# One hybrid mLSTM, short-convolution and gated-FFN decoder layer for prompt and samples

A Trainium2 kernel in raw Bass, and a series of changes to it. Each change is traced through the code, then its result is given.

The sync engine streams weight units into a ring of four slots, `w_raw`, with `load` waiting on `lo_done` before a slot is refilled. ScalarE copies each unit to `w_hi`, the vector engine forms the remainder in `w_lo`, and the tensor engine runs three matmuls per weight tile (high by high, high by low, low by high) into one of four PSUM banks. A loop over heads does the input projection, the mLSTM and the short convolution; an output-projection loop adds the residual through `x2s`; then the up-projection, gating and down-projection run in `CH` = 2 chunks. Each of the three RMS norms takes a ScalarE square root, a vector reciprocal and one Newton step in `refine`. Engines are ordered only by counted semaphores, and many buffers share bytes of `region` through a cursor that is rewound.

## The inputs

The reference program's inputs, by name, type and shape:

~~~text
x_prompt: float32 [1, 256, 2048]
x_sample: float32 [8, 1, 2048]
state_mlstm_C: float32 [1, 8, 8, 128, 256]
state_mlstm_n: float32 [1, 8, 8, 128]
state_mlstm_m: float32 [1, 8, 8]
state_shortconv: float32 [1, 8, 2, 2048]
state_ffnconv: float32 [1, 8, 2, 11264]
meta_tokens: float32 [16, 2048]
norm1_g: float32 [1, 2048]
w_in: float32 [1, 2048, 16400]
b_if: float32 [1, 16]
w_shortconv: float32 [1, 3, 2048]
w_out: float32 [1, 2048, 2048]
norm2_g: float32 [1, 2048]
w_up: float32 [1, 2048, 11264]
w_ffconv: float32 [1, 3, 11264]
w_down: float32 [1, 5632, 2048]
norm_f_g: float32 [2048]
~~~

## The kernel

This version passes the check below. Parts that the changes do not touch are left out, as marked.

~~~python
import numpy as np
import concourse.bass as bass
from concourse import mybir
from contextlib import ExitStack
def hybrid_decoder_step(nc, ins, outs, scratch_rows, scratch_v):
    f32, f32r = mybir.dt.float32, mybir.dt.float32r
    ALU, ACT = mybir.AluOpType, mybir.ActivationFunctionType
    (x_prompt, x_sample, state_C, state_n, state_m, state_sconv, state_fconv, meta, norm1_g,
     w_in, b_if, w_sconv, w_out, norm2_g, w_up, w_fconv, w_down, norm_f_g) = ins
    (y_prompt, y_sample, p_C, p_n, p_m, p_sconv, p_fconv,
     s_C, s_n, s_m, s_sconv, s_fconv) = outs
    P = 128
    D = w_in.shape[1]
    NMETA = meta.shape[0]
    SEQ = x_prompt.shape[1]
    NS = x_sample.shape[0]
    H = state_C.shape[2]
    DK, DV = state_C.shape[3], state_C.shape[4]
    DFF = w_down.shape[1]
    EPS = 1e-6
    KSCALE = DK ** -0.5
    KT = D // P
    FT = DFF // P
    TP = NMETA + SEQ
    NT = TP + NS
    CW = w_sconv.shape[1]
    C0 = NMETA - 2 * (CW - 1)
    M0 = NMETA - (CW - 1)
    NC_ = NT - C0
    NM = NT - M0
    PM = TP - M0
    NF = NT - NMETA
    T2 = TP - 2 * P
    TL = NT - 2 * P
    NLAST = CW - 1 + NS
    OU, OC, OB = 0, D, 2 * D
    OQ = 3 * D
    OK = OQ + H * DK
    OV = OK + H * DK
    OO = OV + H * DV
    OIF = OO + H * DV
    OGA = OIF + 2 * H
    OGB = OGA + D
    KU = 8
    RING = 4
    HST = 15
    CH = 2
    FC = FT // CH
    DOWN_UNITS = ((0, 8), (8, 8), (16, FC - 16))
    HEAD_U = 32
    U_B = H * HEAD_U
    U_C = U_B + 2 * KT
    U_CH = 4 * FC + 3 * KT
    S_B = U_B // 2
    S_C = S_B + KT
    S_CH = 2 * FC + KT
    U_END = U_C + CH * U_CH
    R_EM, R_DEC, R_W, R_ES, RW = PM, 2 * PM, 2 * PM + NS, 2 * PM + 2 * NS, 2 * PM + 3 * NS
# ... lines 59 to 61 left out
    WG = W2 + T2
    WN = WG + 3
    ctx = ExitStack()
    with ctx:
        def sb(name, shape, dt=f32):
            return ctx.enter_context(nc.sbuf_tensor(name, shape, dt))
        def sem(name):
            return ctx.enter_context(nc.semaphore(name))
# ... lines 70 to 90 left out
        REGION = (nc.sbuf_usable_end - base - 64) // 32 * 32
        sb("region", [P, REGION // 4])
        cursor = [0]
        def at(name, shape, dt=f32):
            size = int(np.prod(shape[1:])) * 4
            size = (size + 31) // 32 * 32
            t = nc.alloc_sbuf_tensor_at(name, shape, dt, offset=base + cursor[0])
            cursor[0] += size
            assert cursor[0] <= REGION, (name, cursor[0])
            return t
# ... lines 101 to 146 left out
        n_rows = at("n_rows", [NS * H, P])
        gw = at("gw", [P, KT, 2 * H])
        gwg = at("gwg", [P, KT, 2 * H])
        b_row = at("b_row", [P, 2 * H])
        ssq = at("ssq", [P, 3])
        rms = at("rms", [P, 3])
        msq = at("msq", [P, 3])
        rtok = at("rtok", [P, 3])
        assert cursor[0] <= 2 * KT * NM * 4
        cursor[0] = 2 * KT * NM * 4
        fc_rows = at("fc_rows", [P, 11, P])
        fct = at("fct", [P, NS, CW - 1, 2 * FT])
        tmp_f = at("tmp_f", [P, 2 * FT, NS])
# ... lines 160 to 183 left out
        sqs = at("sqs", [P, NM])
        cursor_co = cursor[0]
        co = at("co", [KT, NLAST, P])
        no = at("no", [NS * H, P])
        pno = at("pno", [H, P])
        rm2 = at("rm2", [P, NM])
        rt2 = at("rt2", [P, NM])
        zs = at("zs", [P, 2, NM])
        cz = at("cz", [P, 2, NF])
        sg = at("sg", [P, NF])
        gg = at("gg", [P, NF])
        hid = at("hid", [P, NF])
        x3 = at("x3", [P, 2, NF])
        xg3 = at("xg3", [P, 2, NF])
        rf = at("rf", [P, 3])
        rfm = at("rfm", [P, 3])
        rfr = at("rfr", [P, 3])
        hh_b = cursor[0]
        cursor[0] = 0
        hl = at("hl", [P, FC, NF], f32r)
        cursor[0] = hh_b
        hh = at("hh", [P, FC, NF], f32r)
        yt = at("yt", [P, 2, D])
        cursor[0] = FC * NF * 4
        ys = at("ys", [NS, D])
        cursor[0] = cursor_co
        uo = at("uo", [2 * FT, NLAST, P])
        bank = [ctx.enter_context(nc.psum_tensor(f"strip{i}", [P, 512], f32)) for i in range(RING)]
        aux = [ctx.enter_context(nc.psum_tensor(f"aux{i}", [P, 512], f32)) for i in range(4)]
# ... lines 213 to 246 left out
        sig_a, sig_o, sig_b = sem("sig_a"), sem("sig_o"), sem("sig_b")
        sq_done, acc_done, x2g_step, acc_clear = (
            sem("sq_done"), sem("acc_done"), sem("x2g_step"), sem("acc_clear"))
        last_turned, last_copied, r2_spread, r2_step, r2_root = (
            sem("last_turned"), sem("last_copied"), sem("r2_spread"), sem("r2_step"), sem("r2_root"))
        fconv_step, sig_f, gg_done, hid_done, hid_split = (
            sem("fconv_step"), sem("sig_f"), sem("gg_done"), sem("hid_done"), sem("hid_split"))
        x3_step, y_turned, y_copied, ssqf_done, rf_step, rf_root, y_done = (
            sem("x3_step"), sem("y_turned"), sem("y_copied"), sem("ssqf_done"), sem("rf_step"),
            sem("rf_root"), sem("y_done"))
        up_turned, up_copied = sem("up_turned"), sem("up_copied")
        last_stored, moved, stored = sem("last_stored"), sem("moved"), sem("stored")
        block = ctx.enter_context(nc.Block())
        def used(u):
            return u + 1 + RING
        def out_of(s):
            return s + 1 + RING
        def col(c, j):
            return vecs[:, bass.ds(c * KT + j, 1)]
        @block.sync
        def _(sp):
            x_t = [(0, 0, NMETA, meta), (0, NMETA, P, x_prompt[0, 0:P - NMETA, :]),
                   (1, 0, P, x_prompt[0, P - NMETA:2 * P - NMETA, :]),
                   (2, 0, T2, x_prompt[0, 2 * P - NMETA:SEQ, :]),
                   (2, T2, TL, x_sample[:, 0, :])]
            for h in range(2):
                for j, a, b, src in x_t:
                    c = slice(h * D // 2, (h + 1) * D // 2)
                    sp.dma_start(x_tok[a:b, j, c], src[:, c]).then_inc(x_in[h], 16)
            sp.sem_inc(lo_done, RING)
            def load(u, slot, src, kk):
                sp.wait_ge(lo_done, u + 1)
                sp.dma_start(w_raw[:, slot, 0:kk * P].rearrange("p (k n) -> p k n", k=kk),
                             src).then_inc(unit_landed[slot], 16)
            w_in_v = w_in[0].rearrange("(k p) n -> p k n", p=P)
            w_out_v = w_out[0].rearrange("(k p) n -> p k n", p=P)
            w_up_v = w_up[0].rearrange("(k p) n -> p k n", p=P)
            w_down_v = w_down[0].rearrange("(k p) n -> p k n", p=P)
            def load_strip(u, i, view, c):
                for h in range(2):
                    load(u + h, (i + h) % RING, view[:, h * KU:(h + 1) * KU, bass.ds(c, P)], KU)
            def front(n):
                for s, c in enumerate((OQ + n * DK, OK + n * DK, OV + n * DV, OV + n * DV + P)):
                    load_strip(n * HEAD_U + 2 * s, 2 * s, w_in_v, c)
            def back(n):
                for jj in range(2):
                    for s, o in enumerate((OU, OC, OB, OGA, OO, OGB)):
                        load_strip(n * HEAD_U + 8 + 12 * jj + 2 * s, 2 * s, w_in_v, n * DV + o + jj * P)
            front(0)
            with sp.Fori(0, H - 1) as n:
                back(n)
                front(n + 1)
            back(H - 1)
            with sp.Fori(0, KT // 4) as i:
                for q in range(4):
                    load_strip(i * 8 + (U_B + 2 * q), 2 * q, w_out_v, i * (4 * P) + q * P)
            for c in range(CH):
                u0 = U_C + c * U_CH
                with sp.Fori(1, FC // 2 + 1) as i:
                    for p in range(2):
                        f = i * (2 * P) + (c * FC + p - 2) * P
                        load_strip(i * 8 + (u0 + 4 * p - 8), 0, w_up_v, f + DFF)
                        load_strip(i * 8 + (u0 + 4 * p - 6), 2, w_up_v, f)
                u1 = u0 + 4 * FC
                with sp.Fori(0, KT // 4) as i:
                    for q in range(4):
                        for h, (k, kk) in enumerate(DOWN_UNITS):
                            load(i * 12 + (u1 + 3 * q + h), (3 * q + h) % RING,
                                 w_down_v[:, c * FC + k:c * FC + k + kk, bass.ds(i * (4 * P) + q * P, P)], kk)
            sp.wait_ge(y_done, 1)
            sp.dma_start(y_prompt[0, 0:P, :], yt[:, 0, :]).then_inc(stored, 16)
            sp.wait_ge(y_done, 2)
            sp.dma_start(y_sample[:, 0, :], ys[:, :]).then_inc(stored, 16)
        @block.gpsimd
        def _(g):
# ... lines 322 to 332 left out
            g.dma_start(b_row[:, :], b_if.broadcast_to([P, 2 * H])).then_inc(gates_in, 16)
            g.dma_start(sc_rows[:, :, :], state_sconv[0].rearrange("b t (j p) -> (b t j) p", p=P)
                        .rearrange("(h r) p -> r h p", h=2)).then_inc(states_in, 16)
            g.dma_start(n_rows[:, :], state_n[0].rearrange("b h k -> (b h) k")).then_inc(states_in, 16)
            with nc.allow_non_contiguous_dma(reason="64 stabilisers"):
                g.dma_start(mp[:, :], state_m[0].rearrange("b h -> h b")).then_inc(states_in, 16)
            g.dma_start(fc_rows[:, :, :], state_fconv[0].rearrange("b t (f p) -> (b t f) p", p=P)
                        .rearrange("(h r) p -> r h p", r=P)).then_inc(fconv_in, 16)
            g.dma_start(s_sconv[0, :, 0, :], state_sconv[0, :, 1, :]).then_inc(moved, 16)
            g.dma_start(s_fconv[0, :, 0, :], state_fconv[0, :, 1, :]).then_inc(moved, 16)
            g.memset(acc[:, :], 0.0).then_inc(const_done, 1)
            g.memset(gz[:, :, :], 0.0).then_inc(const_done, 1)
            g.memset(a3[:, :, :], 0.0).then_inc(const_done, 1)
            g.memset(ones_row[:, :], 1.0).then_inc(const_done, 1)
            for k in range(KT):
                g.wait_ge(x_copied, k + 1)
                if k == 0:
                    g.wait_ge(copied, 1)
                g.tensor_scalar(xh[:, k, :], xres[:, k, :], vecs[:, k:k + 1], None, ALU.mult).then_inc(xh_done, 1)
                if k == 0:
                    g.wait_ge(gates_in, 32)
# ... lines 354 to 371 left out
            def spread(lo, n):
                return vecs[:, lo:lo + n].unsqueeze(2).broadcast_to([P, n, NS])
# ... lines 374 to 449 left out
        def _(act):
            def split_hi(u, slot, n16):
                act.wait_ge(unit_landed[slot], n16)
                act.wait_ge(unit_used, u + 1)
                act.activation(w_hi[:, slot, :], w_raw[:, slot, :], ACT.Copy).then_inc(hi_done, 1)
            def ahead(u0, i):
                slot = i % RING
                turn = u0 // RING + i // RING + 1 if isinstance(u0, int) else None
                return slot, turn
            def step(n, per, base_u, i):
                u4 = n * per + (base_u + i + RING)
                split_hi(u4, i % RING, n * (16 * per // RING) + 16 * ((base_u + i) // RING + 2))
# ... lines 462 to 466 left out
            def squares(j):
                r = P if j < 2 else TL
                if j > 0:
                    act.wait_ge(ssq_done, j)
                act.activation(sq_junk[0:r, :], x_tok[0:r, j, :], ACT.Square, accum_out=ssq[0:r, j:j + 1]).then_inc(ssq_done, 1)
            act.wait_ge(x_in[0], 16 * 5)
            act.wait_ge(x_in[1], 16 * 5)
            split_hi(0, 0, 16)
            split_hi(1, 1, 16)
            squares(0)
            split_hi(2, 2, 16)
            squares(1)
            split_hi(3, 3, 16)
            squares(2)
            act.wait_ge(ms_done, 2)
            act.activation(rms[:, 0:2], msq[:, 0:2], ACT.Sqrt).then_inc(rms_done, 1)
            act.activation(rms[0:TL, 2:3], msq[0:TL, 2:3], ACT.Sqrt).then_inc(rms_done, 1)
            def front(n, first=False):
                for i in range(8):
                    step(n, HEAD_U, 0, i)
                    if first and i == 0:
                        act.wait_ge(g_step, 4)
                        act.activation(gex[:, :, :], gabs[:, :, :], ACT.Exp).then_inc(g_act, 1)
                    if first and i == 2:
                        act.wait_ge(g_step, 5)
                        act.activation(gln[:, :, :], gex[:, :, :], ACT.Ln).then_inc(g_act, 1)
                        for t in range(2):
                            act.wait_ge(f_turned, 1 + t)
                            act.activation(fct[:, :, :, :].rearrange("p b t f -> p (b t f)")[:, 512 * t:512 * t + 512],
                                           aux[2 + t][:, :], ACT.Copy).then_inc(copied, 1)
                    if first and i == 4:
                        act.wait_ge(f_turned, 3)
                        act.activation(fct[:, :, :, :].rearrange("p b t f -> p (b t f)")[:, 1024:11 * P],
                                       aux[0][:, 0:3 * P], ACT.Copy).then_inc(copied, 1)
                        act.wait_ge(f_turned, 4)
                        act.activation(scn[:, :], aux[2][:, 0:2 * P + NS * H], ACT.Copy).then_inc(copied, 1)
                    if first and i == 6:
                        act.wait_ge(s_step, 13)
                        act.activation(rows[:, R_EM:RW], ex[:, :], ACT.Exp).then_inc(rows_done, 1)
                        act.wait_ge(rows_done, 1)
                        act.dma_start(scratch_rows, rows[:, :]).then_inc(rows_stored, 16)
                        act.dma_start(p_m.rearrange("a b h -> h (a b)"), mt[:, TP - 1:TP]).then_inc(rows_stored, 16)
                        with nc.allow_non_contiguous_dma(reason="64 stabilisers"):
                            act.dma_start(s_m[0].rearrange("b h -> h b"), ms_[:, :]).then_inc(rows_stored, 16)
                        act.wait_ge(rows_stored, 48)
                    if i == 7:
                        if not first:
                            act.wait_ge(h_step, n * HST)
                            act.wait_ge(n_step, n * 2)
                            act.wait_ge(c_updated, n)
                            act.wait_ge(c_stored, n * 16)
                        else:
                            act.wait_ge(pre_step, 6)
                        act.dma_start(rb[:, :], scratch_rows[bass.ds(n, 1), :].broadcast_to([P, RW])).then_inc(rb_in, 16)
                        act.dma_start(c_st[:, :, :], state_C[0].rearrange("b h k v -> h k b v")[n]).then_inc(c_in, 16)
            def back(n):
                j0 = n * 2
                s0 = n * 16
                for i in range(8, HEAD_U):
# ... lines 526 to 541 left out
                    if i == 11:
                        act.wait_ge(vs_stored, n * 16 + 16)
                        act.dma_start(vb[:, :, :].rearrange("p b v -> p (b v)"),
                                      scratch_v[bass.ds(n, 1), :].broadcast_to([P, NS * DV])).then_inc(vb_in, 16)
                    if i == 14:
                        act.wait_ge(cn_done, n + 1)
# ... lines 548 to 569 left out
            def square_into(m, src):
                act.wait_ge(acc_done, m)
                act.activation(sqs[:, 0:src.shape[1]], src, ACT.Square).then_inc(sq_done, 1)
            with act.Fori(0, KT // 4) as n:
                for q in range(4):
                    step(n, 8, U_B, 2 * q)
# ... lines 576 to 579 left out
            for t in range(2):
                act.activation(co[:, 4 * t:4 * t + 4, :].rearrange("j t p -> j (t p)"), aux[1 + t][0:KT, :], ACT.Copy)
            act.activation(co[:, 8:10, :].rearrange("j t p -> j (t p)"), aux[3][0:KT, 0:2 * P], ACT.Copy).then_inc(last_copied, 1)
            act.activation(no[:, :], aux[3][0:NS * H, 2 * P:3 * P], ACT.Copy)
            act.activation(pno[:, :], aux[3][0:H, 3 * P:4 * P], ACT.Copy).then_inc(last_copied, 1)
            act.wait_ge(r2_step, 1)
            act.activation(rt2[:, :], rm2[:, :], ACT.Sqrt).then_inc(r2_root, 1)
            act.wait_ge(last_copied, 2)
            for t in range(NLAST):
                dst = p_sconv[0, 0, t, :] if t < CW - 1 else s_sconv[0, t - (CW - 1), CW - 2, :]
                act.dma_start(dst.rearrange("(j p) -> j p", p=P), co[:, t, :]).then_inc(last_stored, 16)
            act.dma_start(s_n[0].rearrange("b h k -> (b h) k"), no[:, :]).then_inc(last_stored, 16)
            act.dma_start(p_n[0, 0], pno[:, :]).then_inc(last_stored, 16)
            for c in range(CH):
                u0 = U_C + c * U_CH
                with act.Fori(0, FC // 2) as n:
                    for p in range(2):
                        step(n, 8, u0, 4 * p)
                        step(n, 8, u0, 4 * p + 1)
                        act.wait_ge(fconv_step, n * 20 + (10 * c * FC + 10 * p + 5))
                        act.activation(sg[:, :], cz[:, 0, :], ACT.Sigmoid).then_inc(sig_f, 1)
                        step(n, 8, u0, 4 * p + 2)
                        step(n, 8, u0, 4 * p + 3)
                u1 = u0 + 4 * FC
                if c == 0:
                    with act.Fori(0, KT // 4) as n:
                        for i in range(12):
                            step(n, 12, u1, i)
            for m in range(KT):
# ... lines 609 to 611 left out
                if m == 1:
                    act.wait_ge(last_stored, 16 * (NLAST + 2))
                    for t in range(3):
                        act.wait_ge(up_turned, t + 1)
# ... lines 616 to 618 left out
                    act.wait_ge(up_copied, 3)
                    for t in range(NLAST):
                        dst = p_fconv[0, 0, t, :] if t < CW - 1 else s_fconv[0, t - (CW - 1), CW - 2, :]
                        act.dma_start(dst.rearrange("(f p) -> f p", p=P), uo[:, t, :]).then_inc(stored, 16)
                act.wait_ge(x3_step, 2 * m + 1)
                square_into(KT + m, x3[:, m % 2, :])
# ... lines 625 to 630 left out
            gq = KT // 4 - 1
            act.wait_ge(y_turned, KT)
            for t in range(2):
                act.activation(yt[:, t, 512 * gq:512 * gq + 512], aux[t][:, :], ACT.Copy).then_inc(y_copied, 1)
            act.activation(ys[:, 512 * gq:512 * gq + 512], aux[2][0:NS, :], ACT.Copy).then_inc(y_copied, 1)
            act.wait_ge(rf_step, 2)
            act.activation(rfr[:, 0:2], rfm[:, 0:2], ACT.Sqrt).then_inc(rf_root, 1)
            act.activation(rfr[0:NS, 2:3], rfm[0:NS, 2:3], ACT.Sqrt).then_inc(rf_root, 1)
            act.wait_ge(rf_step, 12)
            act.wait_ge(y_copied, 3 * KT // 4)
            act.activation(yt[:, 1, :], yt[:, 1, :], ACT.Copy, scale=rf[:, 1:2]).then_inc(rf_root, 1)
            act.wait_ge(rf_root, 3)
            act.dma_start(y_prompt[0, P:2 * P, :], yt[:, 1, :]).then_inc(stored, 16)
            act.wait_ge(pc_stored, 16 * H)
            act.wait_ge(c_stored, 16 * H)
            act.wait_ge(moved, 16 * 2)
            act.wait_ge(stored, 16 * (NLAST + 3))
        @block.vector
        def _(v):
            def split_lo(u, slot):
                v.wait_ge(hi_done, u + 1)
                v.tensor_tensor(w_lo[:, slot, :], w_raw[:, slot, :], w_hi[:, slot, :].bitcast(f32),
                                ALU.subtract).then_inc(lo_done, 1)
            def step(n, per, base_u, i):
                split_lo(n * per + (base_u + i + RING), i % RING)
            def take(u, s, b, out, c0, width):
                v.wait_ge(unit_used, used(u))
                v.tensor_tensor(out, bank[b][:, 0:width], rbc[:, c0:c0 + width], ALU.mult).then_inc(evacuated, 1)
            def refine(r, c, root, mean, out, done, d0):
                v.reciprocal(out[0:r, c], root[0:r, c]).then_inc(done, 1)
                v.wait_ge(done, d0 + 1)
                v.tensor_tensor(root[0:r, c], out[0:r, c], out[0:r, c], ALU.mult).then_inc(done, 1)
                v.wait_ge(done, d0 + 2)
                v.scalar_tensor_tensor(out=root[0:r, c], in0=root[0:r, c], scalar=-0.5, in1=mean[0:r, c],
                                       op0=ALU.mult, op1=ALU.mult).then_inc(done, 1)
                v.wait_ge(done, d0 + 3)
                v.tensor_scalar(root[0:r, c], root[0:r, c], 1.5, None, ALU.add).then_inc(done, 1)
                v.wait_ge(done, d0 + 4)
                v.tensor_tensor(out[0:r, c], out[0:r, c], root[0:r, c], ALU.mult).then_inc(done, 1)
            v.sem_inc(evacuated, RING)
            for k in range(KT):
                v.wait_ge(xh_done, k + 1)
                v.scalar_tensor_tensor(out=xl[:, k, :], in0=xres[:, k, :], scalar=vecs[:, k:k + 1],
                                       in1=xh[:, k, :].bitcast(f32), op0=ALU.mult, op1=ALU.subtract).then_inc(xl_done, 1)
            for u in range(RING):
                split_lo(u, u)
            v.wait_ge(ssq_done, 3)
            v.tensor_scalar(msq[:, 0:2], ssq[:, 0:2], 1.0 / D, EPS, ALU.mult, ALU.add).then_inc(ms_done, 1)
            v.tensor_scalar(msq[0:TL, 2:3], ssq[0:TL, 2:3], 1.0 / D, EPS, ALU.mult, ALU.add).then_inc(ms_done, 1)
            v.wait_ge(rms_done, 2)
            for j, (r, c) in enumerate(((P, slice(0, 2)), (TL, slice(2, 3)))):
                refine(r, c, rms, msq, rtok, rtok_done, 5 * j)
            v.wait_ge(rtok_done, 10)
            for j in range(3):
                r = P if j < 2 else TL
                v.tensor_scalar(diag[0:r, j, :], ident[0:r, :], rtok[0:r, j:j + 1], None, ALU.mult).then_inc(diag_done, 1)
            v.wait_ge(gz_done, 1)
            for j in range(3):
                r = P if j < 2 else TL
                v.scalar_tensor_tensor(out=gz[0:r, j, :], in0=aux[1][0:r, 16 * j:16 * j + 16], scalar=rtok[0:r, j:j + 1],
                                       in1=b_row[0:r, :], op0=ALU.mult, op1=ALU.add).then_inc(g_step, 1)
            v.wait_ge(g_step, 3)
            v.scalar_tensor_tensor(out=gabs[:, :, :], in0=gz[:, :, H:2 * H], scalar=-1.0, in1=gz[:, :, H:2 * H],
                                   op0=ALU.mult, op1=ALU.min).then_inc(g_step, 1)
            def front(n, first=False):
                u0 = n * HEAD_U
                s0 = n * 16
                for i in range(8):
                    step(n, HEAD_U, 0, i)
                    if first and i == 0:
                        v.wait_ge(g_act, 1)
                        v.tensor_scalar(gex[:, :, :], gex[:, :, :], 1.0, None, ALU.add).then_inc(g_step, 1)
                    if first and i == 1:
                        v.wait_ge(r_spread, 1)
                        v.tensor_copy(rbc[:, :], aux[0][:, 0:NT]).then_inc(r_done, 1)
                        v.wait_ge(r_done, 1)
                    if first and i == 2:
                        v.wait_ge(g_act, 2)
                        v.scalar_tensor_tensor(out=lft[:, :, :], in0=gz[:, :, H:2 * H], scalar=0.0, in1=gln[:, :, :],
                                               op0=ALU.min, op1=ALU.subtract).then_inc(g_step, 1)
                    if first and i == 4:
                        v.wait_ge(g_turned, 1)
                        v.tensor_copy(lf[:, :], aux[3][0:H, 0:NT]).then_inc(s_step, 1)
                        v.tensor_copy(ig[:, :], aux[1][0:H, 0:NT]).then_inc(s_step, 1)
                        v.wait_ge(s_step, 1)
                        v.tensor_tensor_scan(bcum[:, :], ones_row[:, :], lf[:, 0:TP], 0.0, ALU.mult, ALU.add).then_inc(s_step, 1)
                        v.wait_ge(s_step, 3)
                        v.tensor_tensor(aa[:, :], ig[:, 0:TP], bcum[:, :], ALU.subtract).then_inc(s_step, 1)
                        v.wait_ge(s_step, 4)
                        v.tensor_tensor_scan(mm_[:, :], ones_row[:, :], aa[:, :], 0.0, ALU.mult, ALU.max).then_inc(s_step, 1)
                        v.wait_ge(states_in, 48)
                        v.tensor_tensor(t1[:, :], lf[:, TP:NT], mp[:, :], ALU.add).then_inc(s_step, 1)
                        v.wait_ge(s_step, 6)
                        v.tensor_scalar(rows[:, 0:PM], mm_[:, M0:TP], -1.0, None, ALU.mult).then_inc(s_step, 1)
                        v.tensor_tensor(mt[:, :], bcum[:, :], mm_[:, :], ALU.add).then_inc(s_step, 1)
                        v.tensor_tensor(ms_[:, :], t1[:, :], ig[:, TP:NT], ALU.max).then_inc(s_step, 1)
                        v.wait_ge(s_step, 9)
                        v.tensor_scalar(ex[:, 0:PM], mt[:, M0:TP], -1.0, None, ALU.mult).then_inc(s_step, 1)
                        v.tensor_tensor(ex[:, PM:PM + NS], t1[:, :], ms_[:, :], ALU.subtract).then_inc(s_step, 1)
                        v.tensor_tensor(ex[:, PM + NS:PM + 2 * NS], ig[:, TP:NT], ms_[:, :], ALU.subtract).then_inc(s_step, 1)
                        v.tensor_scalar(ex[:, PM + 2 * NS:PM + 3 * NS], ms_[:, :], -1.0, None, ALU.mult).then_inc(s_step, 1)
                    if first and i == 6:
                        v.wait_ge(a_turned, 1)
                        v.tensor_copy(a3[:, 0:2, :], aux[3][:, 0:2 * H].rearrange("p (j h) -> p j h", j=2)).then_inc(a3_done, 1)
                        v.tensor_copy(a3[0:T2, 2, :], aux[3][0:T2, 2 * H:3 * H]).then_inc(a3_done, 1)
                        v.wait_ge(a3_done, 2)
                    if i == 1:
                        take(u0 + 1, s0, 0, q_t[:, :], M0, NM)
                    if i == 3:
                        take(u0 + 3, s0 + 1, 1, k_t[:, :], 0, NT)
                    if i == 5:
                        take(u0 + 5, s0 + 2, 2, v_t[:, 0, :], 0, NT)
                    if i == 7:
                        take(u0 + 7, s0 + 3, 3, v_t[:, 1, :], 0, NT)
            dec = rb[:, R_DEC:R_DEC + NS]
            def back(n):
# ... lines 747 to 749 left out
                for i in range(8, HEAD_U):
                    step(n, HEAD_U, 0, i)
                    if i == 8:
# ... lines 753 to 758 left out
                        v.tensor_scalar(sn[:, :], scn[:, 2 * P:].rearrange("p (b h) -> p b h", b=NS)[:, :, bass.ds(n, 1)]
                                        .rearrange("p b a -> p (b a)"), 1.0, None, ALU.mult).then_inc(sn_done, 1)
                        v.wait_ge(sn_done, n + 1)
                        v.tensor_tensor(qp[:, NS:2 * NS], q_t[:, PM:NM], sn[:, :], ALU.mult).then_inc(qn_done, 1)
# ... lines 763 to 769 left out
                    if i == 14:
# ... lines 771 to 790 left out
                        v.wait_ge(h_step, hs + 9)
                        v.reciprocal(rden[:, :], den[:, :]).then_inc(h_step, 1)
                        v.wait_ge(h_step, hs + 11)
                        v.tensor_tensor(h_t[:, :, PM:NM], num_s[:, :, :], rden[:, PM:NM].unsqueeze(1).broadcast_to([P, 2, NS]),
# ... lines 795 to 798 left out
                    if i == 16:
# ... lines 800 to 803 left out
                        v.wait_ge(pc_done, n + 1)
                        v.tensor_scalar(pn_new[:, bass.ds(n, 1)], pc[:, DV:DV + 1], 1.0, None, ALU.mult).then_inc(n_step, 1)
                    for jj in range(2):
                        j = n * 2 + jj
# ... lines 808 to 813 left out
                        if k == 12:
                            v.wait_ge(cu_done, j + 1)
                            v.tensor_scalar(cu_last[:, :, bass.ds(j, 1)].rearrange("p t a -> p (t a)"), cu[:, NC_ - NLAST:NC_],
                                            1.0, None, ALU.mult).then_inc(conv_step, 1)
                            v.tensor_scalar(cv[:, :], cu[:, 2:NC_], col(5, j), None, ALU.mult).then_inc(conv_step, 1)
                            v.wait_ge(conv_step, j * 5 + 2)
                            v.scalar_tensor_tensor(out=cv[:, 0:PM], in0=cu[:, 1:1 + PM], scalar=col(4, j), in1=cv[:, 0:PM],
# ... lines 821 to 835 left out
                        if (k == 20 and jj == 0) or (k == 19 and jj == 1):
# ... lines 837 to 840 left out
                            v.tensor_tensor(ml[:, bass.ds(j, 1), :].rearrange("p a t -> p (a t)"), mx[:, :],
                                            mh[:, bass.ds(j, 1), :].rearrange("p a t -> p (a t)").bitcast(f32),
                                            ALU.subtract).then_inc(mix_split, 1)
            front(0, first=True)
            with v.Fori(0, H - 1) as n:
                back(n)
                front(n + 1)
            back(H - 1)
            def tile_of(t, m, a, b):
                return t[:, bass.ds(m, 1), a:b].rearrange("p a t -> p (a t)")
            v.wait_ge(c_stored, 16 * H)
            v.wait_ge(pc_stored, 16 * H)
            with v.Fori(0, KT // 4) as n:
                for q in range(4):
                    m = n * 4 + q
                    step(n, 8, U_B, 2 * q)
                    step(n, 8, U_B, 2 * q + 1)
                    v.wait_ge(unit_used, used(n * 8 + (U_B + 2 * q + 1)))
                    v.wait_ge(sq_done, m)
                    v.wait_ge(x2g_step, m * 2)
                    v.tensor_tensor(x2s[:, :], bank[q][:, 0:NM], tile_of(xres, m, M0, NT), ALU.add).then_inc(evacuated, 1)
                    v.wait_ge(evacuated, out_of(n * 4 + (S_B + q)))
                    v.tensor_scalar(tile_of(xh, m, 0, NM), x2s[:, :], col(1, m), None, ALU.mult).then_inc(x2g_step, 1)
                    v.tensor_scalar(tile_of(xres, m, M0, NT), x2s[:, :], 1.0, None, ALU.mult)
                    v.wait_ge(x2g_step, m * 2 + 1)
                    v.scalar_tensor_tensor(out=tile_of(xl, m, 0, NM), in0=x2s[:, :], scalar=col(1, m),
                                           in1=tile_of(xh, m, 0, NM).bitcast(f32), op0=ALU.mult,
                                           op1=ALU.subtract).then_inc(x2g_step, 1)
            v.wait_ge(r2_spread, 1)
            v.tensor_scalar(rm2[:, :], aux[0][:, 0:NM], 1.0 / D, EPS, ALU.mult, ALU.add).then_inc(r2_step, 1)
            v.wait_ge(r2_root, 1)
            refine(P, slice(0, NM), rt2, rm2, rbc, r2_step, 1)
            v.wait_ge(r2_step, 6)
            for c in range(CH):
                u0 = U_C + c * U_CH
                s0 = S_C + c * S_CH
                with v.Fori(0, FC // 2) as n:
                    for p in range(2):
                        f = n * 2 + (c * FC + p)
                        for z in range(2):
                            fz = f + (FT if z == 0 else 0)
                            q = 2 * p + z
                            cs = n * 20 + (10 * c * FC + 5 * q)
                            step(n, 8, u0, 2 * q)
                            step(n, 8, u0, 2 * q + 1)
                            take(n * 8 + (u0 + 2 * q + 1), None, q, zs[:, z, :], 0, NM)
                            v.wait_ge(evacuated, out_of(n * 4 + (s0 + q)))
                            v.tensor_scalar(up_last[:, :, bass.ds(fz, 1)].rearrange("p t a -> p (t a)"),
                                            zs[:, z, NM - NLAST:NM], 1.0, None, ALU.mult).then_inc(fconv_step, 1)
                            wcol = [vecs[:, bass.ds(fz + (6 * KT + t * 2 * FT), 1)] for t in range(CW)]
                            v.tensor_scalar(cz[:, z, :], zs[:, z, 2:NM], wcol[2], None, ALU.mult).then_inc(fconv_step, 1)
                            v.wait_ge(fconv_step, cs + 2)
                            v.scalar_tensor_tensor(out=cz[:, z, 0:SEQ], in0=zs[:, z, 1:1 + SEQ], scalar=wcol[1],
# ... lines 894 to 902 left out
                        fl = n * 2 + p
                        v.tensor_scalar(tile_of(hh, fl, 0, NF), hid[:, :], 1.0, None, ALU.mult).then_inc(hid_split, 1)
                        v.wait_ge(hid_split, f * 2 + 1)
                        v.tensor_tensor(tile_of(hl, fl, 0, NF), hid[:, :], tile_of(hh, fl, 0, NF).bitcast(f32),
# ... lines 907 to 919 left out
            for m in range(KT):
# ... lines 921 to 928 left out
                if m >= 2:
                    v.wait_ge(y_turned, m - 1)
                v.tensor_scalar(xg3[:, m % 2, :], x3[:, m % 2, :], vecs[:, 2 * KT + m:2 * KT + m + 1], None,
                                ALU.mult).then_inc(x3_step, 1)
            v.wait_ge(ssqf_done, 1)
            v.tensor_scalar(rfm[:, 0:2], aux[3][:, 0:2], 1.0 / D, EPS, ALU.mult, ALU.add).then_inc(rf_step, 1)
            v.tensor_scalar(rfm[0:NS, 2:3], aux[3][0:NS, 2:3], 1.0 / D, EPS, ALU.mult, ALU.add).then_inc(rf_step, 1)
            v.wait_ge(rf_root, 2)
            refine(P, slice(0, 2), rfr, rfm, rf, rf_step, 2)
            refine(NS, slice(2, 3), rfr, rfm, rf, rf_step, 7)
            v.wait_ge(rf_step, 12)
            v.wait_ge(y_copied, 3 * KT // 4)
            v.tensor_scalar(yt[:, 0, :], yt[:, 0, :], rf[:, 0:1], None, ALU.mult).then_inc(y_done, 1)
            v.tensor_scalar(ys[:, :], ys[:, :], rf[0:NS, 2:3], None, ALU.mult).then_inc(y_done, 1)
        @block.tensor
        def _(pe):
            def turn(out, in_, k):
                return pe.transpose(out, in_, ident[0:k, 0:k])
# ... lines 947 to 970 left out
            mm.then_inc(gz_done, 1)
            def unit(u, slot, b, k0, kk, rh, rl, c0, c1, first, last):
                pe.wait_ge(lo_done, u + 1 + RING)
                for k in range(kk):
                    w = slice(k * P, (k + 1) * P)
                    for t, (wt, xt) in enumerate(((w_hi, rh), (w_hi, rl), (w_lo, rh))):
                        mm = pe.matmul(bank[b][:, 0:c1 - c0], wt[:, slot, w], xt[:, k0 + k, c0:c1],
                                       start=(first and k == 0 and t == 0), stop=(last and k == kk - 1 and t == 2))
                mm.then_inc(unit_used, 1)
            def strip(s, u, i, b, rh, rl, c0, c1, need=None):
                pe.wait_ge(evacuated, s + 1)
                for h in range(2):
                    if need is not None:
                        pe.wait_ge(need[0], need[1 + h])
                    unit(u + h, (i + h) % RING, b, h * KU, KU, rh, rl, c0, c1, h == 0, h == 1)
            def mix_strip(n, s, c0, c1, need=None):
                strip(n * 16 + s, n * HEAD_U + 2 * s, 2 * s, s % RING, xh, xl, c0, c1, need)
            def front(n, first=False):
                for s in range(4):
                    if first and s == 0:
                        mix_strip(n, 0, M0, NT, (xl_done, KT // 2, KT))
                        pe.wait_ge(diag_done, 3)
                        for j in range(3):
                            r = P if j < 2 else TL
                            mm = pe.matmul(aux[0][:, j * P:j * P + r], ones[0:r, :], diag[0:r, j, 0:r], start=True, stop=True)
                        mm.then_inc(r_spread, 1)
                        pe.wait_ge(fconv_in, 16)
                        for t in range(8):
                            mm = turn(aux[2 + t // 4][:, (t % 4) * P:(t % 4 + 1) * P], fc_rows[:, t, :], P)
                            if t % 4 == 3:
                                mm.then_inc(f_turned, 1)
                    else:
                        mix_strip(n, s, M0 if s == 0 else 0, NT)
                    if first and s == 1:
                        pe.wait_ge(r_done, 1)
                        for t in range(3):
                            mm = turn(aux[0][:, t * P:(t + 1) * P], fc_rows[:, 8 + t, :], P)
                        mm.then_inc(f_turned, 1)
                        pe.wait_ge(states_in, 48)
                        pe.wait_ge(copied, 3)
                        for t in range(2):
                            turn(aux[2][:, t * P:(t + 1) * P], sc_rows[:, t, :], P)
                        turn(aux[2][:, 2 * P:2 * P + NS * H], n_rows[:, :], NS * H).then_inc(f_turned, 1)
                        pe.wait_ge(g_step, 6)
                        for j in range(3):
                            r = P if j < 2 else TL
                            turn(aux[3][0:H, j * P:j * P + r], lft[0:r, j, :], r)
                            mm = turn(aux[1][0:H, j * P:j * P + r], gz[0:r, j, 0:H], r)
                        mm.then_inc(g_turned, 1)
                    if first and s == 2:
                        pe.wait_ge(s_step, 4)
                        for j in range(3):
                            r = P if j < 2 else T2
                            mm = turn(aux[3][0:r, j * H:(j + 1) * H], aa[:, j * P:j * P + r], H)
                        mm.then_inc(a_turned, 1)
# ... lines 1026 to 1082 left out
            for c in range(CH):
# ... lines 1084 to 1091 left out
                def down(s, u, i, b):
                    pe.wait_ge(evacuated, s + 1)
                    for h, (k, kk) in enumerate(DOWN_UNITS):
                        pe.wait_ge(hid_split, 2 * (c * FC + k + kk))
                        unit(u + h, (i + h) % RING, b, k, kk, hh, hl, 0, NF, h == 0, h == len(DOWN_UNITS) - 1)
                if c == 0:
# ... lines 1098 to 1100 left out
            def turn_y(m):
                pe.wait_ge(x3_step, 2 * m + 2)
                if m % 4 == 0:
                    pe.wait_ge(up_copied, 3)
                    pe.wait_ge(y_copied, 3 * (m // 4))
                o = (m % 4) * P
                turn(aux[0][:, o:o + P], xg3[:, m % 2, 0:P], P)
                turn(aux[1][:, o:o + P], xg3[:, m % 2, P:2 * P], P)
                turn(aux[2][0:NS, o:o + P], xg3[:, m % 2, 2 * P:NF], P).then_inc(y_turned, 1)
# ... lines 1110 to 1127 left out
_INS = ['x_prompt', 'x_sample', 'state_mlstm_C', 'state_mlstm_n', 'state_mlstm_m', 'state_shortconv',
        'state_ffnconv', 'meta_tokens', 'norm1_g', 'w_in', 'b_if', 'w_shortconv', 'w_out', 'norm2_g',
        'w_up', 'w_ffconv', 'w_down', 'norm_f_g']
def out_shapes(a):
    depth, nb, heads, dk, dv = a['state_mlstm_C'].shape
    b, seq, d = a['x_prompt'].shape
    rows, ff2 = a['state_ffnconv'].shape[2:]
    return [(b, seq, d), a['x_sample'].shape, (depth, b, heads, dk, dv), (depth, b, heads, dk), (depth, b, heads),
            (depth, b, rows, d), (depth, b, rows, ff2), (depth, nb, heads, dk, dv), (depth, nb, heads, dk),
            (depth, nb, heads), (depth, nb, rows, d), (depth, nb, rows, ff2)]
def build(arrays):
# ... lines 1139 to 1142 left out
    ins = [nc.dram_tensor(f"in_{n}", arrays[n].shape, f32, kind="ExternalInput").ap() for n in _INS]
    outs = [nc.dram_tensor(f"out_{i}", s, f32, kind="ExternalOutput").ap() for i, s in enumerate(out_shapes(arrays))]
    nb, heads, _, dv = arrays['state_mlstm_C'].shape[1:]
    seq_w = arrays['x_prompt'].shape[1] + arrays['w_shortconv'].shape[1] - 1
    rows = nc.dram_tensor("scratch_rows", (heads, 2 * seq_w + 3 * nb), f32, kind="Internal").ap()
    vrows = nc.dram_tensor("scratch_v", (heads, nb * dv), f32, kind="Internal").ap()
    hybrid_decoder_step(nc, ins, outs, rows, vrows)
    return nc
def kernel(**inputs):
    from concourse.bass_utils import run_bass_kernel_spmd as _run
    arrays = {n: np.ascontiguousarray(inputs[n]) for n in _INS}
    nc = build(arrays)
    r = _run(nc, [{f"in_{n}": arrays[n] for n in _INS}], core_ids=[0])
    return tuple(r.results[0][f"out_{i}"] for i in range(12))
~~~

## The check

Each version is built for the chip and then run in the instruction-level simulator with its race detector on. The run must end, and the outputs must be finite and agree with the reference within bounds. A version can fail by a data race (a PSUM bank conflict among them), a semaphore race, a deadlock, NaN or inf, wrong values, a read of memory that it has not written, or a refusal by the build. The simulator fills memory that was never written with NaN and refuses most reads of bytes that still belong to an earlier tile.

## Change 1, to the kernel above

~~~diff
--- before.py
+++ after.py
@@ -302,11 +302,11 @@
                     load_strip(i * 8 + (U_B + 2 * q), 2 * q, w_out_v, i * (4 * P) + q * P)
             for c in range(CH):
                 u0 = U_C + c * U_CH
-                with sp.Fori(1, FC // 2 + 1) as i:
+                with sp.Fori(0, FC // 2) as i:
                     for p in range(2):
-                        f = i * (2 * P) + (c * FC + p - 2) * P
-                        load_strip(i * 8 + (u0 + 4 * p - 8), 0, w_up_v, f + DFF)
-                        load_strip(i * 8 + (u0 + 4 * p - 6), 2, w_up_v, f)
+                        f = i * (2 * P) + (c * FC + p) * P
+                        load_strip(i * 8 + (u0 + 4 * p), 0, w_up_v, f + DFF)
+                        load_strip(i * 8 + (u0 + 4 * p + 2), 2, w_up_v, f)
                 u1 = u0 + 4 * FC
                 with sp.Fori(0, KT // 4) as i:
                     for q in range(4):
~~~

The change runs the sync engine's up-projection loop from 0 instead of 1 and drops the matching offsets from its expressions. Two things are to be checked: whether every `load_strip` call gets the column that the tensor engine expects for its strip, and whether the unit numbers give `load` the `lo_done` thresholds that belong to each slot.

`fct` holds NS·(CW - 1)·2·FT = 11·128 columns with NS = 8 and CW = 3, so FT is 44, FC is 22 and the loop makes 11 trips either way. The old trip i = 1 gave `f` = 2P + (c·FC + p - 2)·P, which is (c·FC + p)·P; the new trip i = 0 gives the same. The vector program consumes `fz = f + (FT if z == 0 else 0)`, so the half at `f + DFF` comes first and `f` second, the order of the two `load_strip` calls. The last column tile is 20 + 23 + 44 = 87, inside the 88 of `w_up`. Every column matches.

The unit numbers are u0 + 8i + 4p and two more, with h adding 0 or 1. They run from u0 to u0 + 87, and `u1 = u0 + 4 * FC` continues at u0 + 88. U_C is 288 and U_CH is 136, so u0 is 288 or 424, both multiples of 4, and slots 0 to 3 equal the unit modulo RING. `load` waits for `lo_done` at u + 1; with the initial 4 that means unit u - 4, the slot's last holder, has been split.

Verdict: it passes the check.

Result: the version passed the check.

## Change 2, on top of change 1

~~~diff
--- before.py
+++ after.py
@@ -150,7 +150,6 @@
         b_row = at("b_row", [P, 2 * H])
         ssq = at("ssq", [P, 3])
         rms = at("rms", [P, 3])
-        msq = at("msq", [P, 3])
         rtok = at("rtok", [P, 3])
         assert cursor[0] <= 2 * KT * NM * 4
         cursor[0] = 2 * KT * NM * 4
@@ -187,7 +186,6 @@
         no = at("no", [NS * H, P])
         pno = at("pno", [H, P])
         rm2 = at("rm2", [P, NM])
-        rt2 = at("rt2", [P, NM])
         zs = at("zs", [P, 2, NM])
         cz = at("cz", [P, 2, NF])
         sg = at("sg", [P, NF])
@@ -197,7 +195,6 @@
         xg3 = at("xg3", [P, 2, NF])
         rf = at("rf", [P, 3])
         rfm = at("rfm", [P, 3])
-        rfr = at("rfr", [P, 3])
         hh_b = cursor[0]
         cursor[0] = 0
         hl = at("hl", [P, FC, NF], f32r)
@@ -283,6 +280,8 @@
             w_up_v = w_up[0].rearrange("(k p) n -> p k n", p=P)
             w_down_v = w_down[0].rearrange("(k p) n -> p k n", p=P)
             def load_strip(u, i, view, c):
+                if not isinstance(c, int):
+                    c = sp.snap(c)
                 for h in range(2):
                     load(u + h, (i + h) % RING, view[:, h * KU:(h + 1) * KU, bass.ds(c, P)], KU)
             def front(n):
@@ -479,8 +478,8 @@
             split_hi(3, 3, 16)
             squares(2)
             act.wait_ge(ms_done, 2)
-            act.activation(rms[:, 0:2], msq[:, 0:2], ACT.Sqrt).then_inc(rms_done, 1)
-            act.activation(rms[0:TL, 2:3], msq[0:TL, 2:3], ACT.Sqrt).then_inc(rms_done, 1)
+            act.activation(rms[:, 0:2], rtok[:, 0:2], ACT.Sqrt).then_inc(rms_done, 1)
+            act.activation(rms[0:TL, 2:3], rtok[0:TL, 2:3], ACT.Sqrt).then_inc(rms_done, 1)
             def front(n, first=False):
                 for i in range(8):
                     step(n, HEAD_U, 0, i)
@@ -583,7 +582,7 @@
             act.activation(no[:, :], aux[3][0:NS * H, 2 * P:3 * P], ACT.Copy)
             act.activation(pno[:, :], aux[3][0:H, 3 * P:4 * P], ACT.Copy).then_inc(last_copied, 1)
             act.wait_ge(r2_step, 1)
-            act.activation(rt2[:, :], rm2[:, :], ACT.Sqrt).then_inc(r2_root, 1)
+            act.activation(rm2[:, :], rm2[:, :], ACT.Sqrt).then_inc(r2_root, 1)
             act.wait_ge(last_copied, 2)
             for t in range(NLAST):
                 dst = p_sconv[0, 0, t, :] if t < CW - 1 else s_sconv[0, t - (CW - 1), CW - 2, :]
@@ -634,9 +633,9 @@
                 act.activation(yt[:, t, 512 * gq:512 * gq + 512], aux[t][:, :], ACT.Copy).then_inc(y_copied, 1)
             act.activation(ys[:, 512 * gq:512 * gq + 512], aux[2][0:NS, :], ACT.Copy).then_inc(y_copied, 1)
             act.wait_ge(rf_step, 2)
-            act.activation(rfr[:, 0:2], rfm[:, 0:2], ACT.Sqrt).then_inc(rf_root, 1)
-            act.activation(rfr[0:NS, 2:3], rfm[0:NS, 2:3], ACT.Sqrt).then_inc(rf_root, 1)
-            act.wait_ge(rf_step, 12)
+            act.activation(rfm[:, 0:2], rfm[:, 0:2], ACT.Sqrt).then_inc(rf_root, 1)
+            act.activation(rfm[0:NS, 2:3], rfm[0:NS, 2:3], ACT.Sqrt).then_inc(rf_root, 1)
+            act.wait_ge(rf_step, 4)
             act.wait_ge(y_copied, 3 * KT // 4)
             act.activation(yt[:, 1, :], yt[:, 1, :], ACT.Copy, scale=rf[:, 1:2]).then_inc(rf_root, 1)
             act.wait_ge(rf_root, 3)
@@ -675,12 +674,12 @@
             for u in range(RING):
                 split_lo(u, u)
             v.wait_ge(ssq_done, 3)
-            v.tensor_scalar(msq[:, 0:2], ssq[:, 0:2], 1.0 / D, EPS, ALU.mult, ALU.add).then_inc(ms_done, 1)
-            v.tensor_scalar(msq[0:TL, 2:3], ssq[0:TL, 2:3], 1.0 / D, EPS, ALU.mult, ALU.add).then_inc(ms_done, 1)
+            v.tensor_scalar(rtok[:, 0:2], ssq[:, 0:2], 1.0 / D, EPS, ALU.mult, ALU.add).then_inc(ms_done, 1)
+            v.tensor_scalar(rtok[0:TL, 2:3], ssq[0:TL, 2:3], 1.0 / D, EPS, ALU.mult, ALU.add).then_inc(ms_done, 1)
             v.wait_ge(rms_done, 2)
-            for j, (r, c) in enumerate(((P, slice(0, 2)), (TL, slice(2, 3)))):
-                refine(r, c, rms, msq, rtok, rtok_done, 5 * j)
-            v.wait_ge(rtok_done, 10)
+            v.reciprocal(rtok[:, 0:2], rms[:, 0:2]).then_inc(rtok_done, 1)
+            v.reciprocal(rtok[0:TL, 2:3], rms[0:TL, 2:3]).then_inc(rtok_done, 1)
+            v.wait_ge(rtok_done, 2)
             for j in range(3):
                 r = P if j < 2 else TL
                 v.tensor_scalar(diag[0:r, j, :], ident[0:r, :], rtok[0:r, j:j + 1], None, ALU.mult).then_inc(diag_done, 1)
@@ -869,8 +868,8 @@
             v.wait_ge(r2_spread, 1)
             v.tensor_scalar(rm2[:, :], aux[0][:, 0:NM], 1.0 / D, EPS, ALU.mult, ALU.add).then_inc(r2_step, 1)
             v.wait_ge(r2_root, 1)
-            refine(P, slice(0, NM), rt2, rm2, rbc, r2_step, 1)
-            v.wait_ge(r2_step, 6)
+            v.reciprocal(rbc[:, 0:NM], rm2[:, :]).then_inc(r2_step, 1)
+            v.wait_ge(r2_step, 2)
             for c in range(CH):
                 u0 = U_C + c * U_CH
                 s0 = S_C + c * S_CH
@@ -934,9 +933,9 @@
             v.tensor_scalar(rfm[:, 0:2], aux[3][:, 0:2], 1.0 / D, EPS, ALU.mult, ALU.add).then_inc(rf_step, 1)
             v.tensor_scalar(rfm[0:NS, 2:3], aux[3][0:NS, 2:3], 1.0 / D, EPS, ALU.mult, ALU.add).then_inc(rf_step, 1)
             v.wait_ge(rf_root, 2)
-            refine(P, slice(0, 2), rfr, rfm, rf, rf_step, 2)
-            refine(NS, slice(2, 3), rfr, rfm, rf, rf_step, 7)
-            v.wait_ge(rf_step, 12)
+            v.reciprocal(rf[:, 0:2], rfm[:, 0:2]).then_inc(rf_step, 1)
+            v.reciprocal(rf[0:NS, 2:3], rfm[0:NS, 2:3]).then_inc(rf_step, 1)
+            v.wait_ge(rf_step, 4)
             v.wait_ge(y_copied, 3 * KT // 4)
             v.tensor_scalar(yt[:, 0, :], yt[:, 0, :], rf[:, 0:1], None, ALU.mult).then_inc(y_done, 1)
             v.tensor_scalar(ys[:, :], ys[:, :], rf[0:NS, 2:3], None, ALU.mult).then_inc(y_done, 1)
~~~

The change replaces each `refine` call by one reciprocal of a root, drops `msq`, `rt2` and `rfr`, and snaps the column in `load_strip`. Two things are to be checked: whether the new counts on `rtok_done`, `r2_step` and `rf_step` cover every write their readers need, and whether the unrefined reciprocals keep the outputs within bounds.

Two `tensor_scalar` writes of `rtok` bring `ms_done` to 2, two square roots read it and bring `rms_done` to 2, and only then do two reciprocals overwrite `rtok`, bringing `rtok_done` to the 2 awaited before `diag` and `gz`. For `rm2`, the mean square posts `r2_step` 1, the in-place root posts `r2_root` 1, and the reciprocal into `rbc` posts `r2_step` 2, awaited before the up loop's `take`. For `rfm`, two writes post `rf_step` 2, two in-place roots post `rf_root` 2, and two reciprocals into `rf` reach 4. Both the vector engine and ScalarE wait for 4. Each count equals its posts, so every reader is covered.

`refine` multiplied y = 1/root by 1.5 - 0.5·y²·mean, a factor that is 1 for an exact root. Without it the value is still 1/sqrt(mean square + EPS). The Trainium skill's page "ScalarE: Activation LUTs" measures `Sqrt` within 58 ULP over [1, 2), about 7e-6 relative, and a reciprocal passes a relative error on without magnifying it. The scale stays the same function, and the outputs stay within bounds.

Verdict: it passes the check.

Result: the version passed the check.

## Change 3, on top of change 2

~~~diff
--- before.py
+++ after.py
@@ -252,7 +252,7 @@
             sem("x3_step"), sem("y_turned"), sem("y_copied"), sem("ssqf_done"), sem("rf_step"),
             sem("rf_root"), sem("y_done"))
         up_turned, up_copied = sem("up_turned"), sem("up_copied")
-        last_stored, moved, stored = sem("last_stored"), sem("moved"), sem("stored")
+        last_stored, stored = sem("last_stored"), sem("stored")
         block = ctx.enter_context(nc.Block())
         def used(u):
             return u + 1 + RING
@@ -280,8 +280,6 @@
             w_up_v = w_up[0].rearrange("(k p) n -> p k n", p=P)
             w_down_v = w_down[0].rearrange("(k p) n -> p k n", p=P)
             def load_strip(u, i, view, c):
-                if not isinstance(c, int):
-                    c = sp.snap(c)
                 for h in range(2):
                     load(u + h, (i + h) % RING, view[:, h * KU:(h + 1) * KU, bass.ds(c, P)], KU)
             def front(n):
@@ -337,8 +335,8 @@
                 g.dma_start(mp[:, :], state_m[0].rearrange("b h -> h b")).then_inc(states_in, 16)
             g.dma_start(fc_rows[:, :, :], state_fconv[0].rearrange("b t (f p) -> (b t f) p", p=P)
                         .rearrange("(h r) p -> r h p", r=P)).then_inc(fconv_in, 16)
-            g.dma_start(s_sconv[0, :, 0, :], state_sconv[0, :, 1, :]).then_inc(moved, 16)
-            g.dma_start(s_fconv[0, :, 0, :], state_fconv[0, :, 1, :]).then_inc(moved, 16)
+            g.dma_start(s_sconv[0, :, 0, :], state_sconv[0, :, 1, :]).then_inc(stored, 16)
+            g.dma_start(s_fconv[0, :, 0, :], state_fconv[0, :, 1, :]).then_inc(stored, 16)
             g.memset(acc[:, :], 0.0).then_inc(const_done, 1)
             g.memset(gz[:, :, :], 0.0).then_inc(const_done, 1)
             g.memset(a3[:, :, :], 0.0).then_inc(const_done, 1)
@@ -642,8 +640,7 @@
             act.dma_start(y_prompt[0, P:2 * P, :], yt[:, 1, :]).then_inc(stored, 16)
             act.wait_ge(pc_stored, 16 * H)
             act.wait_ge(c_stored, 16 * H)
-            act.wait_ge(moved, 16 * 2)
-            act.wait_ge(stored, 16 * (NLAST + 3))
+            act.wait_ge(stored, 16 * (2 + NLAST + 3))
         @block.vector
         def _(v):
             def split_lo(u, slot):
@@ -655,17 +652,6 @@
             def take(u, s, b, out, c0, width):
                 v.wait_ge(unit_used, used(u))
                 v.tensor_tensor(out, bank[b][:, 0:width], rbc[:, c0:c0 + width], ALU.mult).then_inc(evacuated, 1)
-            def refine(r, c, root, mean, out, done, d0):
-                v.reciprocal(out[0:r, c], root[0:r, c]).then_inc(done, 1)
-                v.wait_ge(done, d0 + 1)
-                v.tensor_tensor(root[0:r, c], out[0:r, c], out[0:r, c], ALU.mult).then_inc(done, 1)
-                v.wait_ge(done, d0 + 2)
-                v.scalar_tensor_tensor(out=root[0:r, c], in0=root[0:r, c], scalar=-0.5, in1=mean[0:r, c],
-                                       op0=ALU.mult, op1=ALU.mult).then_inc(done, 1)
-                v.wait_ge(done, d0 + 3)
-                v.tensor_scalar(root[0:r, c], root[0:r, c], 1.5, None, ALU.add).then_inc(done, 1)
-                v.wait_ge(done, d0 + 4)
-                v.tensor_tensor(out[0:r, c], out[0:r, c], root[0:r, c], ALU.mult).then_inc(done, 1)
             v.sem_inc(evacuated, RING)
             for k in range(KT):
                 v.wait_ge(xh_done, k + 1)
@@ -856,7 +842,6 @@
                     step(n, 8, U_B, 2 * q + 1)
                     v.wait_ge(unit_used, used(n * 8 + (U_B + 2 * q + 1)))
                     v.wait_ge(sq_done, m)
-                    v.wait_ge(x2g_step, m * 2)
                     v.tensor_tensor(x2s[:, :], bank[q][:, 0:NM], tile_of(xres, m, M0, NT), ALU.add).then_inc(evacuated, 1)
                     v.wait_ge(evacuated, out_of(n * 4 + (S_B + q)))
                     v.tensor_scalar(tile_of(xh, m, 0, NM), x2s[:, :], col(1, m), None, ALU.mult).then_inc(x2g_step, 1)
~~~

The change folds `moved` into `stored`, drops the snap in `load_strip`, deletes `refine`, and removes a wait on `x2g_step`. Two things are to be checked: whether `x2s` is overwritten only after the previous iteration's readers have finished with it, and whether the final count on `stored` equals the sum of all increments posted to it.

In the output-projection loop round m writes `x2s` in the add and reads it in three vector instructions; the last, the `scalar_tensor_tensor` into `xl`, brings `x2g_step` to 2m + 2. Take m = 1, whose add overwrites `x2s`. Round 0's `v.wait_ge(x2g_step, m * 2 + 1)` asked for 1, which covers the write of `xh` and not the `scalar_tensor_tensor`. Round 1 then waits on `hi_done`, `unit_used` and `sq_done`. The matmuls behind `unit_used` consume units that `split_lo` handled before round 0's add, and `sq_done` is posted by ScalarE's square.

With `v.wait_ge(x2g_step, m * 2)` removed, no wait before the add counts that last read, and queue position is not a completion. The detector sees an unordered write of `x2s` after a read. On a chip the strict FIFO queue, with two `split_lo` instructions between the two, would likely keep the read ahead; the check's rule is still broken.

`stored` receives 2 posts from sync, NLAST + 1 = 11 from ScalarE and now 2 from gpsimd: 15, equal to 2 + NLAST + 3. That sum is right, but the race decides.

Verdict: it fails with a data race.

Result: the version failed with a data race.

~~~text
RaceCondition: Single-core race (core 0)
WRITE(x2s_123) without proper synchronization with prior op READ(x2s_123) which is DVE instruction #751, but this WRITE is only synchronized with DVE instructions through #749.
Prior Instruction I-2902 : DVE TensorScalarPtr out=[dt.float32r@xl_set:R[DVE_tmp_2900][[4480, 128], [1, 266]]] in=[dt.float32@x2s_123_set:[[266, 128], [1, 266]], dt.float32@vecs_set:R[DVE_tmp_2892][[360, 128], [1, 1]], dt.float32@xh_set:R[DVE_tmp_2885][[4480, 128], [1, 266]]] op0=AluOpType.mult reverse0=False op1=AluOpType.subtract reverse1=False apply_transpose=False is_tensor_scalar_addr=False is_scalar_tensor_tensor=True is_tensor_tensor_scan=False negate_second_output=False  update:S[x2g_step]++1
[cut]
~~~
